# A change to a kernel

A Trainium2 kernel in raw Bass. Each change is traced through the code before it is run; then its result is given, and at the end why.

## The inputs

From the reference program:

~~~python
D_MODEL = 2048
BATCH = 1
SEQ = 512
DEPTH = 2
GRID_W = 64
CTX_LEN = 256
HEAD_DIM = 128
N_Q_HEADS = 12
N_KV_HEADS = 4
GQA_GROUP = N_Q_HEADS // N_KV_HEADS
WINDOW = 128
BLOCK = WINDOW
ATTN_WIDTH = N_Q_HEADS * HEAD_DIM
KV_WIDTH = N_KV_HEADS * HEAD_DIM
FOURIER_WIDTH = D_MODEL - ATTN_WIDTH
FOURIER_GROUPS = 4
FOURIER_GROUP_DIM = FOURIER_WIDTH // FOURIER_GROUPS
MIX0_WIDTH = ATTN_WIDTH + FOURIER_WIDTH
SPLIT0 = (ATTN_WIDTH, ATTN_WIDTH + KV_WIDTH, ATTN_WIDTH + 2 * KV_WIDTH,
          ATTN_WIDTH + 2 * KV_WIDTH + FOURIER_WIDTH)
IN0_WIDTH = ATTN_WIDTH + 2 * KV_WIDTH + FOURIER_WIDTH + MIX0_WIDTH
POOL_WINDOWS = (2, 4, 8, 16)
POOL_GROUPS = len(POOL_WINDOWS)
POOL_WIDTH = D_MODEL
POOL_GROUP_DIM = POOL_WIDTH // POOL_GROUPS
IN1_WIDTH = 2 * POOL_WIDTH
ROPE_BASE = 10000.0
ROPE_PAIRS_PER_AXIS = HEAD_DIM // 4
RMS_EPS = 1e-6
kernel_name = "hybrid_swa_fourier_pool_prefix_dit"
_drawn_inputs = setup_inputs
def setup_inputs(seed: int = 0) -> dict:
    key = jax.random.key(seed)
    ks = jax.random.split(key, 20)
    D = D_MODEL
    nrm = jax.random.normal
    f32 = jnp.float32
    return {
        "x": nrm(ks[0], (BATCH, SEQ, D), f32),
        "c": nrm(ks[1], (BATCH, D), f32),
        "ctx": nrm(ks[2], (BATCH, CTX_LEN, D), f32),
        "c_ctx": nrm(ks[3], (D,), f32),
        "l0_norm": 1.0 + 0.1 * nrm(ks[4], (D,), f32),
        "l0_w_mod": nrm(ks[5], (D, 3 * D), f32) * (0.5 * D ** -0.5),
        "l0_b_mod": 0.02 * nrm(ks[6], (3 * D,), f32),
        "l0_w_in": nrm(ks[7], (D, IN0_WIDTH), f32) * D ** -0.5,
        "l0_sink": nrm(ks[8], (N_Q_HEADS,), f32),
        "l0_w_f": nrm(ks[9], (FOURIER_GROUPS, FOURIER_GROUP_DIM, FOURIER_GROUP_DIM), f32) * FOURIER_GROUP_DIM ** -0.5,
        "l0_w_out": nrm(ks[10], (MIX0_WIDTH, D), f32) * MIX0_WIDTH ** -0.5,
        "l1_norm": 1.0 + 0.1 * nrm(ks[11], (D,), f32),
        "l1_w_mod": nrm(ks[12], (D, 3 * D), f32) * (0.5 * D ** -0.5),
        "l1_b_mod": 0.02 * nrm(ks[13], (3 * D,), f32),
        "l1_w_in": nrm(ks[14], (D, IN1_WIDTH), f32) * D ** -0.5,
        "l1_w_grp": nrm(ks[15], (POOL_GROUPS, POOL_GROUP_DIM, POOL_GROUP_DIM), f32) * POOL_GROUP_DIM ** -0.5,
        "l1_scale": 1.0 + 0.1 * nrm(ks[16], (POOL_WIDTH,), f32),
        "l1_w_out": nrm(ks[17], (POOL_WIDTH, D), f32) * POOL_WIDTH ** -0.5,
        "final_norm": 1.0 + 0.1 * nrm(ks[18], (D,), f32),
    }
def setup_inputs(seed=0):
    import zlib
    import numpy as np
    out = dict(_drawn_inputs(seed))
    spreads = {}
    factors = {'ctx': 4.68,
     'l0_norm': 4.558,
     'l0_b_mod': 7.149,
     'l0_sink': 8.0,
     'l1_b_mod': 4.23,
     'l1_scale': 15.145,
     'l1_norm': 3.361}
    for name, (base, spread) in spreads.items():
        noise = np.random.default_rng([zlib.crc32(name.encode()), seed]).standard_normal(out[name].shape)
        drawn = base * np.exp(spread * noise) if base else spread * noise
        out[name] = __import__('jax').numpy.asarray(drawn.astype(out[name].dtype))
    for name, factor in factors.items():
        out[name] = (out[name] * factor).astype(out[name].dtype)
    return out
~~~

## The kernel

This version passes the check below. Parts that the changes do not touch are left out, as marked.

~~~python
from contextlib import ExitStack
import numpy as np
import concourse.bass as bass
from concourse import mybir
P = 128
D = 2048
SEQ = 512
CTX = 256
KT = D // P
GROUP = 4
QUADRANT = P // 4
COLS = GROUP * P
HALVES = KT // 2
HEADS, KV_HEADS = 12, 4
GQA = HEADS // KV_HEADS
BLOCKS = SEQ // P
# ... lines 17 to 20 left out
PAD = 8
WIDE = SEQ + 2 * PAD
SCALE = float(P) ** -0.5
EPS = 1e-6
MASKED = -1.0e30
# ... lines 26 to 32 stand in the diff
RAW_LANDINGS = len(range(0, BATCHES, BATCH_SLOTS))
assert RAW_LANDINGS == len(range(1, BATCHES, BATCH_SLOTS))
B_K, B_V, B_F, B_Q, B_Z, B_O, B_U, B_Z1, B_O1 = starts(1, 1, 1, 3, 4, 4, 4, 4)
LOWER, UPPER = (0, 1, 2, 3), (4, 5, 6, 7)
BANKS = ([LOWER, (6, 7, 4, 5), (2, 3, 0, 1), UPPER, LOWER, UPPER] + [LOWER] * 4 + [UPPER, LOWER] * 8)
POOL_BANKS = (UPPER, LOWER, UPPER, LOWER)
M_O, M_U, M_LATE_U, M_O1, M_END = starts(7, 4, 1, 2, 2)[1:]
M_SCALE, M_SHIFT = 2 * GROUP, 3 * GROUP
EARLY_JOBS = [(2,) * 7 + (0,), (2,) * 7 + (0,), (2,) + (1,) * 7, (2,) + (1,) * 7, (2, 2) + (1,) * 6]
# ... lines 42 to 44 left out
EARLY = KT - GROUP
SQ_X, SQ_C, SQ_0, SQ_1 = starts(KT, PAIRS, KT)
SUM_0, SUM_1, SUM_END = starts(2 + KT, 2 + KT - GROUP)
PIECES, PIECES_BEFORE = 8, 3
V_C, V_BM0, V_BMB, V_G0, V_G1, V_GF, V_LS, V_SINK, V_END = starts(
# ... lines 50 to 58 left out
        self.eng, self.sem, self.base, self.n = eng, sem, 0, 0
# ... lines 60 to 63 left out
    def loop(self, i, per, first=0):
        self.before, self.per = self.n, per
# ... lines 66 to 71 left out
def score_width(k):
    first, end = block_tiles(k // GQA)
    return (end - first) * P + CTX + 1
UNIT_SLOTS = (2, 4, 6, 7, 9, 10, 13)
QUERY_SLOTS = (2, 5, 8)
TILE_SLOTS = (2, 4, 6, 7, 9, 11)
# ... lines 78 to 84 stand in the diff
    for k in range(BATCHES + 2):
        n = counts[k - start] if 0 <= k - start < len(counts) else steady * (k >= start)
        end = {BATCHES: total - GROUP, BATCHES + 1: total}.get(k, at + n)
        steps.append(range(at, end))
        at = end
# ... lines 90 to 95 left out
BY_TILES = 2
# ... lines 97 to 101 left out
HALF = SEQ // 2
QUARTER = HALF // 2
COSINE_TILES = 3
FT_COLS = (QUARTER + 1, QUARTER + 1, QUARTER, QUARTER, QUARTER - 1)
FT_TILES = len(FT_COLS)
# ... lines 107 to 113 stand in the diff
            return scope.enter_context(nc.sbuf_tensor(name, shape, dt))
        def sem(name):
            return whole.enter_context(nc.semaphore(name))
        raw = sb("raw", [P, RAW_SLOTS, 2, COLS], F32)
        w_hi = sb("w_hi", [P, 2, 2, COLS], F32R)
        w_lo = sb("w_lo", [P, 2, 2, COLS], F32R)
        h_hi = sb("h_hi", [P, KT, SEQ], F32R)
        h_lo = sb("h_lo", [P, KT, SEQ], F32R)
        main = sb("main", [P, KT, SEQ], F32)
        tmp = sb("tmp", [P, 2, WIDE], F32)
        scratch = sb("scratch", [P, SEQ], F32)
        vec = sb("vec", [P, V_END], F32)
# ... lines 126 to 137 left out
        cond_row = sb("cond_row", [P, D], F32)
# ... lines 139 to 141 left out
        tok_stat = sb("tok_stat", [P, 2, BLOCKS], F32)
        kv_cols = 2 * (SEQ + CTX) * KV_HEADS + 2 * SEQ
        with ExitStack() as s:
# ... lines 145 to 165 left out
            with ExitStack() as z:
                pooled = sb("pooled", [P, KT, SEQ], F32, z)
        with ExitStack() as s:
            p_hi = sb("p_hi", [P, GROUP, SEQ], F32R, s)
            p_lo = sb("p_lo", [P, GROUP, SEQ], F32R, s)
            ubuf = sb("ubuf", [P, GROUP, WIDE], F32, s)
            rstd = sb("rstd", [P, SEQ], F32, s)
# ... lines 173 to 176 left out
        k_keys, k_values, k_kc, k_vc, k_rope, _ = starts(*[n * KV_HEADS for n in (SEQ, SEQ, CTX, CTX)], 2 * SEQ)
# ... lines 178 to 183 left out
        ident = kv_part(k_rope + 5 * P + 2, [P])
        key_raw = kv_part(k_rope, [2, COLS])
        ctx_t = kv_part(k_keys, [KT, CTX])
        rstd_x = kv_part(k_kc, [SEQ])
        rstd_c = kv_part(k_kc + SEQ, [CTX])
# ... lines 189 to 202 stand in the diff
        mod_units = [raw[:, j] for j in range(RAW_SLOTS)] + [
            t.rearrange("p (a n) -> p a n", a=2) for t in (modchunk[:, 0], modchunk[:, 1], cond_row[:, 0:D // 2], cond_row[:, D // 2:D])]
        last_squares = [tmp[:, 0, 0:SEQ], tmp[:, 1, 0:SEQ], scratch[:], ubuf[:, 1, 0:SEQ]]
        eye = ubuf[:, 3, 0:P]
        def turned_tiles(k, dst):
            tiles, j = score_width(k) // P, k % GQA
            return (dst[:, 0:tiles, j * P:(j + 1) * P],
                    ps_flat[:, 6 * 512:6 * 512 + tiles * P].rearrange("p (t q) -> p t q", q=P))
# ... lines 211 to 218 left out
        fft_landed, attn_landed, stored = sem("fft_landed"), sem("attn_landed"), sem("stored")
# ... lines 220 to 223 left out
        acc_step, modv_ready = sem("acc_step"), sem("modv_ready")
        cond_row_landed, cond_row_tanh = sem("cond_row_landed"), sem("cond_row_tanh")
        cond_row_ready = sem("cond_row_ready")
        squared, sq_summed, sq_added = sem("squared"), sem("sq_summed"), sem("sq_added")
# ... lines 228 to 231 left out
        hi_ready, lo_ready, weights_used = sem("hi_ready"), sem("lo_ready"), sem("weights_used")
        tile_ready, split_hi, split_done = sem("tile_ready"), sem("split_hi"), sem("split_done")
        bank_done, bank_free = sem("bank_done"), sem("bank_free")
# ... lines 235 to 243 left out
        tanh_done = sem("tanh_done")
        ubuf_free = sem("ubuf_free")
        p_hi_ready, p_ready, p_used = sem("p_hi_ready"), sem("p_ready"), sem("p_used")
        grp_free = sem("grp_free")
        gain_ready = sem("gain_ready")
# ... lines 249 to 258 stand in the diff
        ctx_eye = pooled[:, 4, 0:P]
        block = whole.enter_context(nc.Block())
        @block.sync
        def _(sp):
            def load(src, slot):
                sp.dma_start(raw[:, slot].rearrange("p a n -> p (a n)"), src).then_inc(raw_landed[slot], 16)
            def load_batch(k):
                for r in range(2):
                    slot = 2 * (k % BATCH_SLOTS) + r
                    landed = raw_landed[slot] if slot < RAW_SLOTS else batch_landed[slot - RAW_SLOTS]
                    sp.dma_start(mod_units[slot].rearrange("p a n -> p (a n)"), mod0[2 * k + r]).then_inc(landed, 16)
            for q in range(4):
                sp.dma_start(main[:, 4 * q:4 * q + 4].rearrange("p t n -> p (t n)"), xT[q]).then_inc(x_landed[q], 16)
            for k in range(BATCHES):
                if k >= BATCH_SLOTS:
                    sp.wait_ge(mod_used, k + 1 - BATCH_SLOTS)
                load_batch(k)
                if k % GROUP == GROUP - 1 and k < BY_TILES * GROUP:
                    u = k // GROUP
                    if u:
                        sp.wait_ge(lo_ready, u)
                    sp.dma_start(key_raw.rearrange("p a n -> p (a n)"), weights[u]).then_inc(first_key_landed, 16)
                if k == GROUP - 1:
                    sp.dma_start(ctx_t.rearrange("p t n -> p (t n)"), ctxT).then_inc(ctx_landed, 16)
                    sp.dma_start(ctx_eye, ident_in).then_inc(ctx_eye_landed, 16)
            for j in range(RAW_SLOTS):
                sp.wait_ge(mod_used, BATCHES - 3 + j // 2)
                load(weights[HALVES + j], j)
            with sp.Fori(1, (G_END - 1) * HALVES // RAW_SLOTS) as q:
# ... lines 288 to 300 stand in the diff
                pool.dma_start(modchunk[:, slot], src).then_inc(chunk_landed[slot], 16)
            def load_keys(u):
                pool.wait_ge(lo_ready, u)
                pool.dma_start(key_raw.rearrange("p a n -> p (a n)"), weights[u]).then_inc(key_landed, 16)
# ... lines 305 to 307 left out
            pool.dma_start(rope[:], rope_in).then_inc(rope_landed, 16)
            pool.dma_start(edges[:], edges_in).then_inc(rope_landed, 16)
            pool.wait_ge(mod_used, BATCHES)
            pool.dma_start(cond_row[:], cond_in).then_inc(cond_row_landed, 16)
            pool.wait_ge(lo_ready, HALVES)
            pool.dma_start(ident, ident_in).then_inc(attn_landed, 16)
            pool.dma_start(masks[:].rearrange("p a n -> p (a n)"), masks_in).then_inc(attn_landed, 16)
            for j in range(2):
                load(modb[j], j)
            with pool.Fori(1, M_END * HALVES // 2) as q:
# ... lines 318 to 327 stand in the diff
                if isinstance(n, int) and n == G_K and j < HALVES:
                    landed, first = (first_key_landed, 0) if j < BY_TILES else (key_landed, BY_TILES)
                    act.wait_ge(landed, (j + 1 - first) * 16)
                    src = key_raw
                else:
                    act.wait_ge(raw_landed[j % RAW_SLOTS], (n * 2 + (j // RAW_SLOTS - 1 + RAW_LANDINGS)) * 16)
                    src = raw[:, j % RAW_SLOTS]
                if grp is None:
# ... lines 336 to 342 stand in the diff
                nc.scalar.activation(tmp[:, t % 2, 0:SEQ] if t else rstd_x, main[:, t], ACT.Square).then_inc(squared, 1)
            def square_context(j):
                if j == 0:
                    act.wait_ge(ctx_landed, 16)
                if j > CONTEXT_SLOTS:
                    act.wait_ge(ctx_added, j - CONTEXT_SLOTS)
                nc.scalar.activation(context_square(j), ctx_t[:, 2 * j:2 * j + 2].rearrange("p t n -> p (t n)"),
                                     ACT.Square).then_inc(squared, 1)
            def root(k, dst):
# ... lines 352 to 360 left out
            def group(n, b, evac=None, ctx_banks=None, side=None, grp=0, begun=False):
                for s in range(HALVES - 1):
                    if s or not begun:
                        hi(n, s + 2, grp=grp)
                    if side:
                        side(s)
                if evac:
                    for m in range(GROUP):
                        act.wait_ge(bank_done, b * GROUP + m + 1)
                        nc.scalar.copy(evac(m), ps[:, BANKS[b][m]]).then_inc(bank_free, 1)
                else:
                    act.wait_ge(bank_done, (b + 1) * GROUP)
                if ctx_banks:
                    act.wait_ge(cbank_done, ctx_banks)
                hi(n, HALVES + 1)
            act.dma_start(vec[:], vectors).then_inc(vec_landed, 16)
            act.wait_ge(vec_landed, 16)
            nc.scalar.activation(cond_t[:].rearrange("p t v -> p (t v)"), vec[:, V_C:V_BM0], ACT.Tanh,
                                 scale=0.5).then_inc(cond_tanh, 1)
# ... lines 380 to 398 left out
            nc.scalar.copy(rstd_c, ps[:, 5, 0:CTX]).then_inc(rstd_ready, 1)
# ... lines 400 to 407 left out
            for k in range(2):
                half = slice(k * (D // 2), (k + 1) * (D // 2))
# ... lines 410 to 428 left out
            def swap_beside(first, src):
                def side(s):
# ... lines 431 to 557 left out
            def scaled_hi(t):
                nc.scalar.activation(h_hi[:, t], main[:, t], ACT.Identity,
                                     scale=gain[:, 2, t:t + 1]).then_inc(split_hi, 1)
# ... lines 561 to 574 left out
            def pooled_hi(g, kt):
                act.wait_ge(ubuf_free, GROUP * (g + 1) + kt + 1)
                if g:
                    act.wait_ge(p_used, GROUP * (g - 1) + kt + 1)
                nc.scalar.copy(p_hi[:, kt], pooled[:, GROUP * g + kt]).then_inc(p_hi_ready, 1)
            def root_beside(s):
                if s == 0:
                    act.wait_ge(sq_added, SUM_1)
                    nc.scalar.copy(ssum_hi, ssum).then_inc(ssum_hi_ready, 1)
# ... lines 584 to 590 left out
            for g in range(GROUP):
# ... lines 592 to 596 left out
                for m in range(GROUP):
                    t = GROUP * g + m
                    act.wait_ge(p_used, GROUP * (g + 1))
                    nc.scalar.activation(pooled[:, t], ps[:, POOL_BANKS[g][m]], ACT.Identity,
                                         scale=vec[:, V_LS + t:V_LS + t + 1]).then_inc(grp_free, 1)
# ... lines 602 to 606 left out
            def gate_beside(g):
                def side(s):
                    if g >= 0 and s < GROUP:
                        tanh_gate(g, s)
                    if g == GROUP - 2 and 2 * s < EARLY:
                        split(H_MIX1 + 2 * s, pooled[:, 2 * s], h_hi[:, 2 * s])
                        split(H_MIX1 + 2 * s + 1, pooled[:, 2 * s + 1], h_hi[:, 2 * s + 1])
                    if g == GROUP - 1 and s < GROUP:
                        split(H_MIX1 + EARLY + s, pooled[:, EARLY + s], h_hi[:, EARLY + s])
# ... lines 616 to 630 stand in the diff
                    if h == 0 and m == 0:
                        act.wait_ge(sq_added, SUM_END)
                    nc.scalar.activation(last_squares[m][:, halves[h]], main[:, EARLY + m, halves[h]],
                                         ACT.Square).then_inc(squared, 1)
            def half_root(h):
# ... lines 636 to 660 stand in the diff
            modv_flat = modv[:].rearrange("p a t -> p (a t)")
# ... lines 662 to 669 stand in the diff
                nc.vector.tensor_tensor_reduce(
                    out=modchunk[:, half], in0=modchunk[:, half], in1=cond_row[:, half * (D // 2):(half + 1) * (D // 2)],
                    scale=0.5, scalar=0.0, op0=ALU.mult, op1=ALU.add,
                    accum_out=modacc[:, half, j // 2:j // 2 + 1]).then_inc(acc_step, 1)
            def reduced(cg):
                dve.wait_ge(acc_step, cg * HALVES + HALVES)
                chain.link(nc.vector.tensor_tensor(modsum[:], modacc[:, 0], modacc[:, 1], ALU.add))
                nc.vector.tensor_tensor(modv_flat[:, bass.ds(cg * GROUP, GROUP)], modsum[:],
                                        vec[:, bass.ds(cg * GROUP + V_BMB, GROUP)], ALU.add).then_inc(modv_ready, 1)
            def set_of_jobs(cg):
                def at(s):
# ... lines 681 to 684 left out
            def early_jobs(stage):
                first = sum(sum(counts) for counts in EARLY_JOBS[0:stage])
                def at(s):
# ... lines 688 to 694 left out
            def group(n, jobs=None, finish=None, side=None, last=False, begun=False):
                for s in range(HALVES - 1 if not last else HALVES - 2):
                    if s or not begun:
                        lo(n, s + 2)
                    if jobs:
                        jobs(s)
                    if side:
                        side(s)
                if jobs:
                    jobs(HALVES - 1)
                if finish:
                    finish()
                if not last:
                    lo(n, HALVES + 1)
# ... lines 709 to 715 left out
            def normed(x, dst, g, r):
                nc.vector.scalar_tensor_tensor(out=dst, in0=x, scalar=g, in1=r, op0=ALU.mult,
                                               op1=ALU.mult).then_inc(tile_ready, 1)
# ... lines 719 to 735 left out
            def rotate_beside(first, x):
                def side(s):
# ... lines 738 to 1015 left out
            def pool_tile(g, m):
# ... lines 1017 to 1022 left out
                while step < w:
# ... lines 1024 to 1026 left out
                    src, step, buf = tmp[:, buf], 2 * step, 1 - buf
# ... lines 1028 to 1044 left out
            def pool_beside(g):
                def side(s):
# ... lines 1047 to 1054 left out
            def bias_job(g, j):
                for r in range(2):
                    kt = 2 * j + r
# ... lines 1058 to 1080 left out
            def scaled_z(g, m):
                b = B_Z1 + g
                dve.wait_ge(bank_done, b * GROUP + m + 1)
                nc.vector.tensor_tensor(zbuf[m % 2], ps[:, BANKS[b][m]], rstd[:], ALU.mult).then_inc(bank_free, 1)
                dve.wait_ge(bank_free, b * GROUP + m + 1)
                dve.sem_inc(z_ready, 1)
            def gate_pooled(g, m):
# ... lines 1088 to 1092 left out
                nc.vector.scalar_tensor_tensor(out=pooled[:, t], in0=tmp[:, m % 2, 0:SEQ], scalar=1.0,
                                               in1=pooled[:, t], op0=ALU.add, op1=ALU.mult).then_inc(tile_ready, 1)
            def gate_beside(g):
                def side(s):
# ... lines 1097 to 1111 left out
            def finish_z(g):
                dve.wait_ge(bias_reduced, g + 1)
                nc.vector.tensor_copy(zbias[:, 0], ps[:, BIAS_BANKS[g % 2], 0:GROUP])
                nc.vector.tensor_scalar(zbias[:, 1], ps[:, BIAS_BANKS[g % 2], 0:GROUP], 0.5, None,
                                        ALU.mult).then_inc(bias_ready, 1)
# ... lines 1117 to 1123 left out
                if s == GROUP:
                    clear_sum()
            for i in range(GROUP - 1):
                group(G_O1 + i, set_of_jobs(M_O1 + i) if i < 2 else None, lambda: residual(B_O1 + i, i * GROUP, 3),
                      side=open_sums if i == 0 else None)
# ... lines 1129 to 1175 stand in the diff
                                              last_squares[m][:, halves[0]], ALU.add)
                if m < GROUP - 1:
# ... lines 1178 to 1186 stand in the diff
                return nc.tensor.matmul(out, lhsT, rhs, start=start, stop=stop, skip_group_check=True)
            def three(out, a_hi, a_lo, b_hi, b_lo, start, stop):
                mm(out, a_hi, b_hi, start, False)
                mm(out, a_hi, b_lo, False, False)
                return mm(out, a_lo, b_hi, False, stop)
            def unit_bank(s, m, bank):
                for r in range(2):
                    kt, cols = 2 * s + r, slice(m * P, (m + 1) * P)
# ... lines 1195 to 1197 left out
            def context_bank(s, m):
                for r in range(2):
                    kt, cols = 2 * s + r, slice(m * P, (m + 1) * P)
# ... lines 1201 to 1203 left out
            def token_bank(s, m, bank, x_hi=h_hi, x_lo=h_lo):
                for r in range(2):
                    kt, toks = 2 * s + r, slice(m * P, (m + 1) * P)
# ... lines 1207 to 1209 left out
            def unit(n, s, m, bank):
                if m == 0:
                    pe.wait_ge(lo_ready, n * HALVES + (s + 1))
                ins = unit_bank(s, m, bank)
                if s == HALVES - 1:
                    ins.then_inc(bank_done, 1)
                elif m == GROUP - 1:
                    ins.then_inc(weights_used, 1)
            def group(n, b, split_base=None, beside=None):
                for s in range(HALVES):
                    if split_base is not None:
                        pe.wait_ge(split_done, split_base + 2 * s + 2)
                    if s == 0:
                        pe.wait_ge(bank_free, (b - 1) * GROUP)
                    for m in range(GROUP):
                        unit(n, s, m, BANKS[b][m])
                    if beside:
                        beside(s)
            def sum_x():
                pe.wait_ge(sq_summed, KT - 1)
                mm(ps[:, 0], ones, rstd_x, True, True).then_inc(tokens_summed, 1)
# ... lines 1231 to 1243 left out
            def modulate(k):
# ... lines 1245 to 1247 left out
                for j in range(GROUP):
# ... lines 1249 to 1252 left out
                    kt = GROUP * b + j
# ... lines 1254 to 1260 left out
            def unit_part(u, r, half):
                for m in (2 * half, 2 * half + 1):
                    cols = slice(m * P, (m + 1) * P)
# ... lines 1264 to 1366 left out
            def scores(i, k):
# ... lines 1368 to 1374 left out
                at, window, past = 512 - (end - first) * P, slice(first * P, end * P), slice(SEQ, SEQ + CTX)
# ... lines 1376 to 1385 left out
            def attend(i, n):
                first, end = block_tiles(n)
                tiles = list(range(first, end)) + [BLOCKS, BLOCKS + 1]
# ... lines 1389 to 1424 left out
            def sum_squares(s):
                if s == 2:
                    pe.wait_ge(bank_free, (B_O + GROUP) * GROUP)
                    pe.wait_ge(ssum_lo_ready, 1)
                    mm(ps[:, 0], ones_r[:], ssum_hi, True, False)
                    mm(ps[:, 0], ones_r[:], ssum_lo, False, True).then_inc(ssum_done, 1)
# ... lines 1431 to 1434 left out
            for g in range(GROUP):
                for kt in range(GROUP):
                    s = 2 * g + kt // 2
                    pe.wait_ge(p_ready, GROUP * g + kt + 1)
                    pe.wait_ge(lo_ready, G_GRP * HALVES + s + 1)
                    if kt == 0 and g < 2:
                        pe.wait_ge(bank_free, (B_U + 3 + g) * GROUP)
                    if kt == 0 and g >= 2:
                        pe.wait_ge(grp_free, GROUP * (g - 1))
                    for m in range(GROUP):
                        cols = slice(m * P, (m + 1) * P)
# ... lines 1446 to 1448 left out
            def reduce_bias(g):
                def beside(s):
# ... lines 1451 to 1453 left out
                    pe.wait_ge(bank_free, (B_Z1 + g) * GROUP)
# ... lines 1455 to 1461 left out
            for g in range(GROUP):
# ... lines 1463 to 1466 left out
                group(G_Z1 + g, B_Z1 + g, beside=reduce_bias(g))
            pe.wait_ge(bias_ready, GROUP)
            for i in range(GROUP - 1):
                group(G_O1 + i, B_O1 + i, H_MIX1 if i == 0 else None)
            def token_sums(squares, blocks, start=False):
                for b in blocks:
# ... lines 1473 to 1525 stand in the diff
    return np.concatenate(parts)
def rows(w):
    return w.reshape(2, D // 2, -1, P).transpose(2, 0, 3, 1).reshape(-1, P, D // 2)
def per_partition(v):
    return v.reshape(-1, P).T
# ... lines 1531 to 1541 left out
    before, same, after = np.where(k >= q, 0.0, MASKED), np.zeros((P, P)), np.where(k <= q, 0.0, MASKED)
# ... lines 1543 to 1557 left out
        for e, first in enumerate((0, SEQ - PAD)):
# ... lines 1559 to 1567 left out
def layouts(x, c, ctx, c_ctx, l0_norm, l0_w_mod, l0_b_mod, l0_w_in, l0_sink, l0_w_f, l0_w_out,
            l1_norm, l1_w_mod, l1_b_mod, l1_w_in, l1_w_grp, l1_scale, l1_w_out, final_norm):
    mixed = np.roll(np.arange(KT), FG)
    q0, k0, v0, f0, z0 = 0, 3, 4, 5, 6
    in0 = stream(l0_w_in, [k0, v0, f0, q0, q0 + 1, q0 + 2, z0 + 3, z0, z0 + 1, z0 + 2])
    out0 = stream(l0_w_out.reshape(KT, P, D)[mixed].reshape(D, D), range(4))
    down = range(GROUP - 1, -1, -1)
# ... lines 1575 to 1581 stand in the diff
    pairs = [np.concatenate([np.arange(2 * p * P, 2 * (p + 1) * P) + a * D for a in range(2)]) for p in range(PAIRS)]
    sink = np.broadcast_to(l0_sink, (P, HEADS))
    pairs = [pair.reshape(GROUP, GROUP, QUADRANT).transpose(1, 0, 2).reshape(-1) for pair in pairs]
    vectors = np.concatenate([
        cond, np.repeat(b0[:, 0:2 * KT], 2, axis=1), b0[:, 2 * KT:], per_partition(l1_b_mod[scale_first]),
        per_partition(l0_norm), per_partition(l1_norm), per_partition(final_norm), per_partition(l1_scale.reshape(GROUP, D // GROUP)[list(down)].reshape(D)), sink,
    ], axis=1)
    return {
        "mod0": np.concatenate([stream(l0_w_mod[:, pair], [0]) for pair in pairs]),
        "weights": np.concatenate([in0, out0, in1, grp, gate1, out1]),
        "modb": np.concatenate([rows(l0_w_mod[:, 2 * D:]), rows(l1_w_mod[:, scale_first])]),
# ... lines 1593 to 1599 stand in the diff
    from concourse.bass_utils import run_bass_kernel_spmd
    nc = bacc.Bacc("TRN2", target_bir_lowering=False, num_devices=1,
                   dynamic_dma_scratch_size=4096)
    arrays, args = {}, []
    for name, a in {**layouts(**{k: np.asarray(v) for k, v in inputs.items()}), **constants()}.items():
        arrays[f"in_{name}"] = np.ascontiguousarray(a)
        args.append(nc.dram_tensor(f"in_{name}", a.shape, mybir.dt.from_np(a.dtype), kind="ExternalInput").ap())
# ... lines 1607 to 1611 stand in the diff
~~~

## The check

Each version is built for the chip and then run in the instruction-level simulator with its race detector on. The run must end, and the outputs must be finite and agree with the reference within bounds. A version can fail by a data race, a semaphore race, a deadlock, NaN or inf, wrong values, a read of memory that it has not written, or a refusal by the build. The simulator fills memory that was never written with NaN and refuses most reads of bytes that still belong to an earlier tile.

## Change 1, to the kernel above

~~~diff
--- before.py
+++ after.py
@@ -26,7 +26,7 @@
 RAW_SLOTS = 4
 def starts(*sizes):
     return np.cumsum((0,) + sizes).tolist()
-G_K, G_V, G_F, G_Q, G_Z, G_O, G_U, G_GRP, G_Z1, G_O1, G_END = starts(1, 1, 1, 3, 4, 4, 4, 1, 4, 5)
+G_K, G_V, G_F, G_Q, G_Z, G_O, G_U, G_GRP, G_Z1, G_O1, G_END = starts(1, 1, 1, 3, 4, 4, 4, 1, 4, 4)
 PAIRS = KT // 2
 BATCHES = PAIRS * GROUP
 BATCH_SLOTS = 4
@@ -78,7 +78,12 @@
 BANK_STEPS = (3, 2, 2, 2, 3, 2, 2, 3, 2, 2, 3, 2, 2, 2)
 assert sum(BANK_STEPS) == GROUP * HALVES
 BLOCK_SLOTS = (4, 7, 10, 13)
-LATE_POOL_TILES = (0, 1, 2, 3)
+GAINED_TILES = 3 * GROUP
+LATE_BANKS = [(0, 0, 6), (0, 1, 7), (1, 0, 0), (1, 1, 1), (2, 0, 2), (2, 1, 3), (3, 0, 4), (3, 1, 5)]
+LATE_GAINED = 6
+HALVED = HALVES - 3
+OUTPUTS_BEFORE = (5, 1, 1, 1, 3)
+TURNED_EARLY = 1
 MIXER_SLOT, FFT_SLOT = 5, 1
 def opening_steps(start, counts, steady, total):
     at, steps = 0, []
@@ -107,7 +112,7 @@
 *FT_FROM, TURN_COLS = starts(*FT_COLS)
 _, C_ODD, S_ODD, S_EVEN, _ = starts(QUARTER + 1, QUARTER, QUARTER, QUARTER - 1)
 FT_INTO = (0, 0, C_ODD, S_ODD, S_EVEN)
-def build(nc, mod0, weights, modb, cond_in, xT, ctxT, vectors, wf, ident_in, masks_in, rope_in, dft_tok_in,
+def build(nc, mod0, weights, modb, cond_in, xT, ctxT, vectors, wf, final_in, ident_in, masks_in, rope_in, dft_tok_in,
           dft_ch_in, edges_in, outT):
     with ExitStack() as whole:
         def sb(name, shape, dt, scope=whole):
@@ -189,14 +194,17 @@
         sum_c = kv_part(k_kc + SEQ, [2 * CTX])
         mod_turned = kvmem[:, k_vc:k_vc + P]
         cond_cols = kv_part(k_vc + COLS, [KT, 32])
+        last_hi, last_lo = p_hi[:, 0:2], p_lo[:, 0:2]
         ssum, ssum_hi, ssum_lo = ubuf[:, 0, 0:SEQ], p_hi[:, 0], p_lo[:, 0]
         ps = whole.enter_context(nc.psum_tensor("ps", [P, 8, 512], F32))
         ps_flat = ps[:].rearrange("p b n -> p (b n)")
-        ROW_BANKS, TOK_BANK, ROOT_BANKS = (6, 7), 4, (5, 6)
+        ROW_BANKS, TOK_BANK, ROOT_BANK = (6, 7), 4, 5
         halves = (slice(0, HALF), slice(HALF, SEQ))
-        half_banks = [[ps[:, m // 2, halves[m % 2]] for m in range(GROUP)], [ps[:, bank, 0:HALF] for bank in (2, 3, 7, 0)]]
+        half_banks = [[ps[:, BANKS[B_O1 + 3][m], half] for m in range(GROUP)] for half in halves]
         half_blocks = ((0, 1), (2, 3))
-        finals = pooled[:].rearrange("p a n -> p (a n)").rearrange("p (h t n) -> p h t n", h=2, t=KT)
+        finals = pooled[:].rearrange("p a n -> p (a n)")[:, 0:KT * HALF].rearrange("p (t n) -> p t n", t=KT)
+        late_finals = pooled[:].rearrange("p a n -> p (a n)")[:, KT * HALF:].rearrange("p (b g n) -> p b g n", b=2, g=GROUP)
+        final_rows = cond_row[:, 0:COLS]
         bias_acc = [ubuf[:, 1, 0:SEQ], ubuf[:, 2, 0:SEQ]]
         zbuf = [ubuf[:, 0, 0:SEQ], ubuf[:, 3, 0:SEQ]]
         row_tanh = tmp[:].rearrange("p a n -> p (a n)")[:, 0:D // 2]
@@ -249,10 +257,10 @@
         bias_step, bias_reduced, bias_ready = sem("bias_step"), sem("bias_reduced"), sem("bias_ready")
         z_ready = sem("z_ready")
         tok_summed, tok_ready, root_ready = sem("tok_summed"), sem("tok_ready"), sem("root_ready")
-        root_spread, root_copied, eye_landed = sem("root_spread"), sem("root_copied"), sem("eye_landed")
+        root_spread, eye_landed = sem("root_spread"), sem("eye_landed")
         half_added = sem("half_added")
-        gained, out_ready, pool_out = sem("gained"), sem("out_ready"), sem("pool_out")
-        pool_stored = sem("pool_stored")
+        gained, out_ready = sem("gained"), sem("out_ready")
+        late_turned, late_scaled, final_landed = sem("late_turned"), sem("late_scaled"), sem("final_landed")
         def context_square(j):
             slot = (j - 1) % CONTEXT_SLOTS
             return (tmp, rope)[slot // 2][:, slot % 2, 0:2 * CTX] if j else sum_c
@@ -288,13 +296,16 @@
                 for j in range(RAW_SLOTS):
                     sp.wait_ge(lo_ready, q * RAW_SLOTS + (HALVES + j + 1 - RAW_SLOTS))
                     load(weights[q * RAW_SLOTS + (HALVES + j)], j)
-            late = len(LATE_POOL_TILES)
-            for h in range(2):
-                first = (0, late)[h]
-                for t in range(first, KT, 2):
-                    sp.wait_ge(out_ready, h * KT + t + 2 - first)
-                    sp.dma_start(outT[h, t // 2], finals[:, h, t:t + 2].rearrange("p t n -> p (t n)")).then_inc(stored, 16)
-            sp.wait_ge(stored, 16 * (KT - late // 2))
+            for t in range(0, KT, 2):
+                sp.wait_ge(out_ready, t + 2)
+                sp.dma_start(outT[0, t // 2], finals[:, t:t + 2].rearrange("p t n -> p (t n)")).then_inc(stored, 16)
+            for j, (g, b, _) in enumerate(LATE_BANKS):
+                if j < LATE_GAINED:
+                    sp.wait_ge(late_scaled, j + 1)
+                else:
+                    sp.wait_ge(out_ready, KT + j - LATE_GAINED + 1)
+                sp.dma_start(outT[1, b * GROUP + g], late_finals[:, b, g]).then_inc(stored, 16)
+            sp.wait_ge(stored, 16 * (KT // 2 + len(LATE_BANKS)))
         @block.gpsimd
         def _(pool):
             def load(src, slot):
@@ -318,10 +329,8 @@
                 for j in range(2):
                     pool.wait_ge(acc_step, q * 2 + (j - 1))
                     load(modb[q * 2 + j], j)
-            pool.wait_ge(root_copied, 1)
-            for t in LATE_POOL_TILES:
-                nc.gpsimd.tensor_tensor(finals[:, 1, t], main[:, t, halves[1]], rstd[:, halves[1]],
-                                        ALU.mult).then_inc(pool_out, 1)
+            pool.wait_ge(acc_step, M_END * HALVES)
+            pool.dma_start(final_rows, final_in).then_inc(final_landed, 16)
         @block.scalar
         def _(act):
             def hi(n, j, grp=0, free=True):
@@ -336,7 +345,8 @@
                     act.wait_ge(p_used, 2 * (j - 2) + 2)
                 elif free and j <= HALVES:
                     act.wait_ge(weights_used, (n - grp) * (HALVES - 1) + (j - 1))
-                nc.scalar.copy(w_hi[:, j % 2], src).then_inc(hi_ready, 1)
+                last = isinstance(n, int) and n == G_END - 1 and j == HALVES - 1
+                nc.scalar.copy(last_hi if last else w_hi[:, j % 2], src).then_inc(hi_ready, 1)
             def square(t):
                 if t >= 3:
                     act.wait_ge(sq_summed, t - 2)
@@ -616,15 +626,18 @@
                 return side
             for i in range(GROUP):
                 group(G_Z1 + i, B_Z1 + i, side=gate_beside(i - 1), grp=1)
+            def gain_tiles(i):
+                act.wait_ge(squared, SQ_1 + (i + 1) * GROUP)
+                for t in range(i * GROUP, (i + 1) * GROUP):
+                    nc.scalar.activation(main[:, t], main[:, t], ACT.Identity,
+                                         scale=vec[:, V_GF + t:V_GF + t + 1]).then_inc(gained, 1)
             for i in range(GROUP - 1):
                 group(G_O1 + i, B_O1 + i, side=gate_beside(GROUP - 1) if i == 0 else None, grp=1)
                 residual_squares(B_O1 + i, SUM_1 + i * GROUP, i * GROUP, range(GROUP if i < GROUP - 2 else 2))
                 if i == 0:
                     act.dma_start(eye, ident_in).then_inc(eye_landed, 16)
-                    act.wait_ge(squared, SQ_1 + GROUP)
-                    for t in LATE_POOL_TILES:
-                        nc.scalar.activation(main[:, t], main[:, t], ACT.Identity,
-                                             scale=vec[:, V_GF + t:V_GF + t + 1]).then_inc(gained, 1)
+                if i < GROUP - 2:
+                    gain_tiles(i)
             def half_squares(h):
                 for m in range(GROUP):
                     act.wait_ge(bank_free, (B_O1 + 3 + h) * GROUP + m + 1)
@@ -636,25 +649,22 @@
                 act.wait_ge(tok_ready, h + 1)
                 nc.scalar.activation(tok_stat[:, 0, 2 * h:2 * h + 2], tok_stat[:, 1, 2 * h:2 * h + 2],
                                      ACT.Sqrt).then_inc(root_ready, 1)
-            def late_squares(s):
+            for s in range(HALVES - 2):
+                hi(G_END - 1, s + 2, grp=1)
                 if s == 0:
                     i = GROUP - 2
                     residual_squares(B_O1 + i, SUM_1 + i * GROUP, i * GROUP, range(2, GROUP))
-            group(G_END - 2, B_O1 + 3, grp=1, side=late_squares)
+                if s == 1:
+                    gain_tiles(GROUP - 2)
             half_squares(0)
-            hi(G_END - 1, 2, grp=1)
-            hi(G_END - 1, 3, grp=1)
             half_root(0)
-            for s in range(2, HALVES - 2):
-                hi(G_END - 1, s + 2, grp=1)
             half_squares(1)
             half_root(1)
-            act.wait_ge(root_spread, 3)
-            nc.scalar.copy(rstd[:, halves[1]], ps[:, ROOT_BANKS[1], halves[1]]).then_inc(root_copied, 1)
-            for k in range(0, len(LATE_POOL_TILES), 2):
-                act.wait_ge(pool_out, k + 2)
-                act.dma_start(outT[1, k // 2], finals[:, 1, k:k + 2].rearrange("p t n -> p (t n)")).then_inc(pool_stored, 16)
-            act.wait_ge(pool_stored, 16 * (len(LATE_POOL_TILES) // 2))
+            act.wait_ge(root_ready, 2)
+            for j, (g, b, bank) in enumerate(LATE_BANKS[0:LATE_GAINED]):
+                act.wait_ge(late_turned, j + 1)
+                nc.scalar.activation(late_finals[:, b, g], ps[:, bank], ACT.Identity,
+                                     scale=tok_stat[:, 0, 2 + b:3 + b]).then_inc(late_scaled, 1)
         @block.vector
         def _(dve):
             chain = Chain(dve, own)
@@ -662,8 +672,10 @@
             def lo(n, j):
                 dve.wait_ge(hi_ready, n * HALVES + (j + 1))
                 src = key_raw if isinstance(n, int) and n == G_K and j < HALVES else raw[:, j % RAW_SLOTS]
-                nc.vector.tensor_tensor(w_lo[:, j % 2], src, w_hi[:, j % 2].bitcast(F32),
-                                        ALU.subtract).then_inc(lo_ready, 1)
+                high, low = w_hi[:, j % 2], w_lo[:, j % 2]
+                if isinstance(n, int) and n == G_END - 1 and j == HALVES - 1:
+                    high, low = last_hi, last_lo
+                nc.vector.tensor_tensor(low, src, high.bitcast(F32), ALU.subtract).then_inc(lo_ready, 1)
             def job(cg, j):
                 half = j % 2
                 dve.wait_ge(chunk_landed[half], (cg * GROUP + (j // 2 + 1)) * 16)
@@ -1129,47 +1141,44 @@
                 add_squares(SQ_1 + i * GROUP, SUM_1 + i * GROUP, range(GROUP if i < GROUP - 2 else 2))
             dve.wait_ge(modv_ready, M_END)
             def half_residual(h, m):
-                dve.wait_ge(bank_done, (B_O1 + 3 + h) * GROUP + (2 * (m // 2) + 2, m + 1)[h])
+                dve.wait_ge(bank_done, (B_O1 + 3 + h) * GROUP + m + 1)
                 t = EARLY + m
                 nc.vector.scalar_tensor_tensor(out=main[:, t, halves[h]], in0=half_banks[h][m],
                                                scalar=modv[:, 3, t:t + 1], in1=main[:, t, halves[h]], op0=ALU.mult,
                                                op1=ALU.add).then_inc(bank_free, 1)
-            def first_residual():
-                for m in range(GROUP):
-                    half_residual(0, m)
             def half_variance(h):
                 dve.wait_ge(tok_summed, h + 1)
                 cols = slice(2 * h, 2 * h + 2)
                 chain.link(nc.vector.tensor_scalar(tok_stat[:, 0, cols], ps[:, TOK_BANK, cols], 1.0 / D, EPS,
                                                    ALU.mult, ALU.add))
                 nc.vector.reciprocal(tok_stat[:, 1, cols], tok_stat[:, 0, cols]).then_inc(tok_ready, 1)
-            def half_outputs(h, tiles):
-                dve.wait_ge(root_spread, h + 1)
-                dve.wait_ge(gained, len(LATE_POOL_TILES))
+            def half_outputs(tiles):
+                dve.wait_ge(root_spread, 1)
+                dve.wait_ge(gained, GAINED_TILES)
                 for t in tiles:
-                    x, root = main[:, t, halves[h]], ps[:, ROOT_BANKS[0], halves[h]]
-                    if t in LATE_POOL_TILES:
-                        ins = nc.vector.tensor_tensor(finals[:, h, t], x, root, ALU.mult)
+                    x, root = main[:, t, halves[0]], ps[:, ROOT_BANK, halves[0]]
+                    if t < GAINED_TILES:
+                        ins = nc.vector.tensor_tensor(finals[:, t], x, root, ALU.mult)
                     else:
-                        ins = nc.vector.scalar_tensor_tensor(out=finals[:, h, t], in0=x, scalar=vec[:, V_GF + t:V_GF + t + 1],
+                        ins = nc.vector.scalar_tensor_tensor(out=finals[:, t], in0=x, scalar=vec[:, V_GF + t:V_GF + t + 1],
                                                              in1=root, op0=ALU.mult, op1=ALU.mult)
                     ins.then_inc(out_ready, 1)
-            def first_half_beside(s):
-                if s == 0:
-                    half_variance(0)
-                if s >= 2:
-                    half_outputs(0, range(3 * (s - 2), 3 * (s - 1)))
-            def second_residual():
-                rest = 3 * (HALVES - 4)
-                for m in range(GROUP):
-                    half_residual(1, m)
-                    if m >= 2:
-                        half_outputs(0, range(rest + 2 * m - 4, rest + 2 * m - 2))
+            def late_outputs():
+                dve.wait_ge(root_ready, 2)
+                dve.wait_ge(final_landed, 16)
+                for j in range(LATE_GAINED, len(LATE_BANKS)):
+                    g, b, bank = LATE_BANKS[j]
+                    dve.wait_ge(late_turned, j + 1)
+                    nc.vector.scalar_tensor_tensor(
+                        out=late_finals[:, b, g], in0=ps[:, bank], scalar=tok_stat[:, 0, 2 + b:3 + b],
+                        in1=final_rows, op0=ALU.mult, op1=ALU.mult).then_inc(out_ready, 1)
             def late_sums(s):
                 if s == 0:
                     i = GROUP - 2
                     add_squares(SQ_1 + i * GROUP, SUM_1 + i * GROUP, range(2, GROUP))
-            group(G_END - 2, None, first_residual, side=late_sums)
+            group(G_END - 1, None, side=late_sums, last=True)
+            for m in range(GROUP):
+                half_residual(0, m)
             for m in range(1, GROUP):
                 dve.wait_ge(squared, SQ_1 + EARLY + m + 1)
                 ins = nc.vector.tensor_tensor(last_squares[0][:, halves[0]], last_squares[0][:, halves[0]],
@@ -1178,9 +1187,17 @@
                     chain.link(ins)
                 else:
                     ins.then_inc(half_added, 1)
-            group(G_END - 1, None, second_residual, side=first_half_beside, last=True)
-            half_variance(1)
-            half_outputs(1, range(len(LATE_POOL_TILES), KT))
+            half_variance(0)
+            at = 0
+            for m, count in enumerate(OUTPUTS_BEFORE):
+                half_outputs(range(at, at + count))
+                at += count
+                if m < GROUP:
+                    half_residual(1, m)
+                else:
+                    half_variance(1)
+            half_outputs(range(at, KT))
+            late_outputs()
         @block.tensor
         def _(pe):
             def mm(out, lhsT, rhs, start, stop):
@@ -1473,53 +1490,66 @@
                     ins = mm(ps[:, TOK_BANK, b:b + 1], squares[:, b * P:(b + 1) * P], ones[:, 0:1], start and b == 0, False)
                 return ins
             def half_unit(h, s, m):
-                if m == 0:
-                    pe.wait_ge(lo_ready, (G_END - 2 + h) * HALVES + (s + 1))
+                if h == 0 and m == 0:
+                    pe.wait_ge(lo_ready, (G_END - 1) * HALVES + (s + 1))
+                high, low = (w_hi[:, s % 2], w_lo[:, s % 2]) if s < HALVES - 1 else (last_hi, last_lo)
                 for r in range(2):
                     kt, cols = 2 * s + r, slice(m * P, (m + 1) * P)
-                    ins = three(half_banks[h][m], w_hi[:, s % 2, r, cols], w_lo[:, s % 2, r, cols], h_hi[:, kt, halves[h]],
-                                h_lo[:, kt, halves[h]], kt == 0 and (h == 1 or m % 2 == 0), kt == KT - 1)
+                    ins = three(half_banks[h][m], high[:, r, cols], low[:, r, cols], h_hi[:, kt, halves[h]],
+                                h_lo[:, kt, halves[h]], False, kt == KT - 1)
                 if s == HALVES - 1:
                     ins.then_inc(bank_done, 1)
-                elif m == GROUP - 1:
-                    ins.then_inc(weights_used, 1)
-            def spread_root(h):
-                pe.wait_ge(root_ready, h + 1)
-                if h == 0:
-                    pe.wait_ge(eye_landed, 16)
-                else:
+            def spread_root():
+                pe.wait_ge(root_ready, 1)
+                pe.wait_ge(eye_landed, 16)
+                for b in half_blocks[0]:
+                    ins = mm(ps[:, ROOT_BANK, b * P:(b + 1) * P], tok_stat[:, 0, b:b + 1].broadcast_to([P, P]), eye, b == 0, True)
+                ins.then_inc(root_spread, 1)
+            def turn_late(j):
+                g, b, bank = LATE_BANKS[j]
+                if j == 0:
+                    pe.wait_ge(gained, GAINED_TILES)
+                if bank == TOK_BANK:
+                    pe.wait_ge(tok_ready, 2)
+                elif bank == ROOT_BANK:
                     pe.wait_ge(out_ready, KT)
-                for bank in ROOT_BANKS[0:h + 1]:
-                    for b in half_blocks[h]:
-                        ins = mm(ps[:, bank, b * P:(b + 1) * P], tok_stat[:, 0, b:b + 1].broadcast_to([P, P]), eye, b % 2 == 0, True)
-                    ins.then_inc(root_spread, 1)
-            for s in range(HALVES):
-                if s == 0:
-                    pe.wait_ge(bank_free, (B_O1 + 2) * GROUP)
+                elif bank in LOWER:
+                    pe.wait_ge(bank_free, (B_O1 + 4) * GROUP + bank + 1)
+                for m in range(GROUP):
+                    ins = nc.tensor.transpose(ps[:, bank, m * P:(m + 1) * P],
+                                              main[:, g * GROUP + m, (2 + b) * P:(3 + b) * P], eye)
+                ins.then_inc(late_turned, 1)
+            pe.wait_ge(bank_free, (B_O1 + 2) * GROUP)
+            for s in range(HALVED):
+                for m in range(GROUP):
+                    unit(G_END - 1, s, m, BANKS[B_O1 + 3][m])
+            for s in range(HALVED, HALVES):
                 for m in range(GROUP):
                     half_unit(0, s, m)
                 if s == HALVES - 2:
                     pe.wait_ge(bank_free, (B_O1 + 3) * GROUP)
                     pe.wait_ge(sq_added, SUM_END)
                     token_sums(ssum, range(BLOCKS), start=True)
-            for s in range(HALVES):
+            for s in range(HALVED, HALVES):
                 for m in range(GROUP):
-                    if s == 0 and m == GROUP - 1:
-                        pe.wait_ge(bank_free, (B_O1 + 3) * GROUP + 2)
                     half_unit(1, s, m)
+                    if s == HALVES - 2 and m == 1:
+                        spread_root()
                     if s == HALVES - 1 and m == 2:
                         pe.wait_ge(squared, SQ_1 + EARLY + GROUP + 1)
                         token_sums(last_squares[0], half_blocks[1])
-                if s == 1:
+                if s == HALVED:
                     pe.wait_ge(half_added, 1)
                     token_sums(last_squares[0], half_blocks[0]).then_inc(tok_summed, 1)
-                if s == 2:
-                    spread_root(0)
             for m in range(1, GROUP):
+                if m == GROUP - 1:
+                    for j in range(TURNED_EARLY):
+                        turn_late(j)
                 pe.wait_ge(squared, SQ_1 + EARLY + GROUP + m + 1)
                 ins = token_sums(last_squares[m], half_blocks[1])
             ins.then_inc(tok_summed, 1)
-            spread_root(1)
+            for j in range(TURNED_EARLY, len(LATE_BANKS)):
+                turn_late(j)
 def stream(w, col_groups):
     parts = [w[:, g * COLS:(g + 1) * COLS].reshape(-1, 2, P, COLS).transpose(0, 2, 1, 3).reshape(-1, P, 2 * COLS)
              for g in col_groups]
@@ -1575,7 +1605,7 @@
     in1 = stream(l1_w_in, down)
     grp = np.concatenate([stream(l1_w_grp[g], [0]) for g in down])
     gate1 = stream(l1_w_in, [GROUP + g for g in down])
-    out1 = stream(l1_w_out.reshape(GROUP, D // GROUP, D)[list(down)].reshape(D, D), [0, 1, 2, 3, 3])
+    out1 = stream(l1_w_out.reshape(GROUP, D // GROUP, D)[list(down)].reshape(D, D), range(GROUP))
     cond = np.stack([per_partition(c[0]), per_partition(c_ctx)], axis=2).reshape(P, -1)
     b0 = per_partition(l0_b_mod)
     scale_first = np.r_[D:2 * D, 0:D, 2 * D:3 * D]
@@ -1593,7 +1623,7 @@
         "cond": np.broadcast_to(c[0], (P, D)),
         "xT": x[0].T.reshape(4, 4, P, SEQ).transpose(0, 2, 1, 3).reshape(4, P, 4 * SEQ),
         "ctxT": ctx[0].T.reshape(KT, P, CTX).transpose(1, 0, 2).reshape(P, KT * CTX),
-        "vectors": vectors, "wf": l0_w_f,
+        "vectors": vectors, "wf": l0_w_f, "final": np.broadcast_to(final_norm[GAINED_TILES * P:], (P, D - GAINED_TILES * P)),
     }
 def kernel(**inputs):
     import concourse.bacc as bacc
@@ -1607,5 +1637,7 @@
     out = nc.dram_tensor("out", (2, KT // 2, P, SEQ), F32, kind="ExternalOutput").ap()
     build(nc, *args, out)
     result = run_bass_kernel_spmd(nc, [arrays], core_ids=[0]).results[0]["out"]
-    halves = np.asarray(result).reshape(2, KT // 2, P, 2, HALF).transpose(0, 4, 1, 3, 2)
-    return np.ascontiguousarray(halves.reshape(SEQ, D))[None]
+    early, late = np.asarray(result)
+    early = early.reshape(KT // 2, P, 2, HALF).transpose(3, 0, 2, 1).reshape(HALF, D)
+    late = late.reshape(2, GROUP, P, COLS).transpose(0, 2, 1, 3).reshape(HALF, D)
+    return np.ascontiguousarray(np.concatenate([early, late]))[None]
~~~

### Trace

1. The diff, hunk by hunk.
 - `G_END` loses one group: the last `starts` size goes from 5 to 4.
 - New constants: `GAINED_TILES` 12, `LATE_BANKS`, `LATE_GAINED` 6, `HALVED` = 8-3 = 5, `OUTPUTS_BEFORE`, `TURNED_EARLY`.
 - `build` gains `final_in`. `last_hi`, `last_lo` are views of `p_hi`, `p_lo`. `half_banks` becomes the two column halves of `BANKS[B_O1 + 3]`. `finals`, `late_finals` split `pooled`; `final_rows` lies in `cond_row`.
 - Semaphores: `root_copied`, `pool_out`, `pool_stored` go; `late_turned`, `late_scaled`, `final_landed` come.
 - SP stores 8 early and 8 late pieces. Pool loads `final_rows`.
 - ACT: `hi` sends the last tile to `last_hi`; `gain_tiles` covers 12 tiles; the final tile loop and the late scaling are new.
 - DVE: `lo` uses `last_lo`; residual waits, outputs and tail are reordered.
 - PE: `half_unit` loses its `weights_used` increment; units 0..4 are full width, units 5..7 run in halves; `turn_late` is new.
 - Host: `out1` has 4 column groups, plus the "final" input and the output reassembly.

2. Group and bank numbers. The group starts are K 0, V 1, F 2, Q 3, Z 6, O 10, U 14, GRP 18, Z1 19, O1 23, END 27. The bank starts are 0, 1, 2, 3, 6, 10, 14, 18 and B_O1 = 22. `BANKS` has 6+4+16 = 26 entries, and entry 25 is LOWER, banks 0..3. Before the last group, PE runs `pe.wait_ge(bank_free, (B_O1 + 2) * GROUP)` = 96, so group 23, the previous LOWER user, has been freed. That start is ordered.

3. Weight stream. SP's loop runs q = 1..51, because (27-1)*8/4 = 52. The last tile index is 51*4+8+3 = 215, and the host supplies 27*8 = 216 tiles. For q = 51, j = 3, SP waits for `lo_ready` 212, after tile 211, which used the same raw slot. The shorter stream agrees with the loop.

4. Does PE give back the weight slots that ACT waits for in the last group? ACT runs `for s in range(HALVES - 2): hi(G_END - 1, s + 2, grp=1)`, so j = 2..7 with `free` at its default True. In `hi`, `grp` is 1 and not None, so the branch is `elif free and j <= HALVES: act.wait_ge(weights_used, (n - grp) * (HALVES - 1) + (j - 1))`. With n = 26 the base is 25*7 = 175.
 - j = 2 waits for 176, unit 0 consumed.
 - j = 4 waits for 178, unit 2 consumed.
 - j = 6 waits for 180, unit 4 consumed.
 - j = 7 waits for 181, unit 5 consumed.
 The new name `last` changes only the destination of the copy. It does not alter the wait.

5. The increments on PE. `unit` has `elif m == GROUP - 1: ins.then_inc(weights_used, 1)`, and the last group calls it under `for s in range(HALVED)`, s = 0..4. That gives five increments, 175 to 180. Units 5, 6 and 7 go through `half_unit`. Its only remaining increment is `if s == HALVES - 1: ins.then_inc(bank_done, 1)`; the `weights_used` lines were deleted. No printed line after s = 4 raises `weights_used`, so it stays at 180 while ACT needs 181.

6. Could the count entering the group exceed 175 through an omitted line? Slot j % 2 was last read by unit j-2, so the wait for base + j-1 is exactly the release of that unit. A surplus of one in the passing code would let `hi` overwrite `w_hi` before PE had read it, in the groups that use the same formula. `grp=1` removes the one group, GRP, that counts with `p_used`. Twenty-five groups of seven give 175. The base stands.

7. Who is caught by the missing increment?
 - ACT stops at j = 7 before the copy into `last_hi`, so `hi_ready` for tile 215 never reaches 216.
 - DVE, in `group(G_END - 1, None, side=late_sums, last=True)`, runs s = 0..5, so `lo(26, 7)` waits for `hi_ready` 216.
 - PE passes units 5 and 6, whose tiles j = 5 and j = 6 have been made. Before the token sums it needs `bank_free` 100 and `sq_added` SUM_END. Those depend on group 24's residuals and on ACT's squares at s = 0, all ahead of the stall. PE then stops in `half_unit(0, 7, 0)` at `lo_ready` 216.
 Three engines wait and no other printed producer exists. SP waits for `out_ready` 2, which DVE never reaches. Whatever the timing, the run cannot end.

8. Does anything fail earlier? `gain_tiles(0)` and `gain_tiles(1)` follow complete squares and wait for SQ_1+4 and SQ_1+8. `gain_tiles(2)` comes at s = 1, after the squares of tiles 10 and 11 at s = 0, and waits for SQ_1+12. Each in-place scale is therefore behind the square that reads the tile. Pool's `final_rows` load waits for `acc_step` M_END*8, after the last job that reads `cond_row`. These close.

9. Shapes and PSUM flags. `pooled` holds 16*512 = 8192 columns: `finals` takes 16*256 = 4096 and `late_finals` 2*4*512 = 4096. `last_hi` is [P, 2, 512], equal to a `w_hi` slot. `half_unit` passes start False onto columns that full-width units 0..4 have already written, so it accumulates as the Trainium skill's PSUM page describes. `turn_late` transposes fp32 data against fp32 `eye` into PSUM, which TensorE may write.

10. A second place: can PE's second halves meet DVE's reads in one bank? `half_residual(0, m)` reads columns 0:256 of bank m after `bank_done`. PE goes on to `half_unit(1, 5, m)`, which writes columns 256:512 of the same bank. With h = 1 it waits for nothing; the first wait, `half_added`, comes after all four m. The PSUM page says a TensorE write and a VectorE read in one bank and quadrant collide even at disjoint columns. No semaphore orders this pair, so it is a possible collision. It lies behind `bank_done` of unit 7, which step 7 shows is never raised.

11. The late banks. Bank 4 waits for `tok_ready` 2, bank 5 for `out_ready` KT, and banks 0..3 for `bank_free` 104 + bank + 1, the second-half residual of that bank. Banks 6 and 7 were group 24's and were freed before the token sums. These are ordered, and equally unreached.

12. Weighing. The missing sixth release of `weights_used` is certain on every schedule and comes first. The unordered bank sharing in step 10 would come later and depends on how the detector treats banks. The forecast is a hang in the last output group, with ACT waiting for `weights_used` 181 at a final value of 180.

Verdict before the run: it deadlocks (chance of passing: 4 in 100).

### Result

The version deadlocked.

~~~text
DeadlockException: Deadlock detected!
simulate(): machine quiescent with 47 timeline(s) still parked — deadlock:
  core 0 I-11283: parked on SemWait { wait: SyncWait { sync_type: semaphore, id: 151, ant_name: Some("lo_ready"), wait_mode: sem_ge_imm, wait_value: Some(216), wait_reg: None }, receive_overhead_ns: 29 }
  core 0 I-113
~~~

## Trying a fix

Steps 4 to 7 found this: `lo_ready` 216 is tile 215, unmade while `weights_used` stays 180 below 181; the message is cut. `last_hi` needs no `w_hi` slot released, so its wait must go. The second edit supplies step 10's missing order, through `bank_free`.

~~~diff
--- before.py
+++ after.py
@@ -651,5 +651,5 @@
                                      ACT.Sqrt).then_inc(root_ready, 1)
             for s in range(HALVES - 2):
-                hi(G_END - 1, s + 2, grp=1)
+                hi(G_END - 1, s + 2, grp=1, free=s + 2 < HALVES - 1)
                 if s == 0:
                     i = GROUP - 2
@@ -1533,4 +1533,6 @@
             for s in range(HALVED, HALVES):
                 for m in range(GROUP):
+                    if s == HALVED:
+                        pe.wait_ge(bank_free, (B_O1 + 3) * GROUP + m + 1)
                     half_unit(1, s, m)
                     if s == HALVES - 2 and m == 1:
~~~

Tile 215 goes to `last_hi`, whose old `p_hi` readers finished groups earlier, so ACT can raise `hi_ready` to 216 and DVE `lo_ready` to 216. Slots of units 5 and 6 stay untouched for both halves. The new waits for `bank_free` 101 to 104 need only residuals behind `bank_done` 101 to 104, already raised by PE, so they close no cycle. The main risk is a fault in the late tail that the hang hid. Chance of passing: 85 in 100.

The patched version passed the check.

The run confirms that the two edits together let the last group end with values within bounds; the patched version was not run on a chip. The first edit cures the deadlock. No run had the first edit without the second, so the pass does not show whether the check would report step 10's pair. The printed tail shows no further place to mend.

## Why change 1 failed

The rule comes from the code: a wait needs increments that can reach its value without passing through the wait itself. In the kernel before the change, `half_unit` raised `weights_used` itself, after the last `m` of every unit but the final one, so each wait in `hi` had its producer.

A chip would hang too: the code leaves no producer for the 181st increment.

The trace in hindsight. The forecast was right. Steps 4, 5 and 7 decided it. Step 6 rests partly on PE and ACT lines left out for the earlier groups, so the base of 175 is counted from the printed formula. The result fits it but does not print it.

The sharing in step 10, PE's `half_unit(1, 5, m)` writing a bank that `half_residual(0, m)` reads, is ordered in the patched version by a wait for `bank_free` before each bank's second half. The failing version deadlocked before that pair could meet.

To carry over. When a change drops the release increments of the last units of a stream, recount every wait on that semaphore to its last trip: a wait computed from a shared formula may still ask for the removed count.
